# A change to a kernel

A Trainium2 kernel in raw Bass. Each change is traced through the code before it is run; then its result is given, and at the end why.

## The inputs

From the reference program:

~~~python
D_MODEL = 1024
BATCH = 1
SEQ = 512
DEPTH = 2
DEC_BATCH = 1
DEC_SEQ = 32
PAST_LEN = 256
CHUNK = 64
Q_BLOCK = 128
H_A = 4
D_A = D_MODEL // 16
DV_A = 2 * D_A
ATT_WIDTH = H_A * DV_A
H_M = 4
D_M = D_MODEL // 16
ML_WIDTH = H_M * D_M
CONV_CH = D_MODEL // 4
CONV_K = 3
MIX_WIDTH = ATT_WIDTH + ML_WIDTH + CONV_CH
H_X = 4
D_X = D_MODEL // H_X
N_MEM = 256
D_FF = -(-8 * D_MODEL // (3 * 256)) * 256
NUM_BUCKETS = 32
MAX_DISTANCE = 128
EPS = 1e-6
IN_WIDTHS = (H_A * 2 * D_A, H_A * 2 * D_A, H_A * DV_A, ML_WIDTH, ML_WIDTH, ML_WIDTH, ML_WIDTH, H_M, H_M, CONV_CH, CONV_CH, CONV_CH)
IN_COLS = sum(IN_WIDTHS)
kernel_name = 'hybrid_streaming_encoder_step'
~~~

The reference program's inputs, by name, type and shape:

~~~text
x_prompt: float32 [1, 512, 1024]
x_sample: float32 [1, 32, 1024]
mem_prompt: float32 [1, 256, 1024]
cache_att_k: float32 [2, 1, 256, 4, 128]
cache_att_v: float32 [2, 1, 256, 4, 128]
cache_mem_k: float32 [2, 1, 256, 4, 256]
cache_mem_v: float32 [2, 1, 256, 4, 256]
state_mlstm_C: float32 [2, 1, 4, 64, 64]
state_mlstm_n: float32 [2, 1, 4, 64]
state_mlstm_m: float32 [2, 1, 4]
state_conv: float32 [2, 1, 2, 256]
norm_mix: float32 [2, 1024]
w_in: float32 [2, 1024, 3336]
mlstm_gate_bias: float32 [2, 2, 4]
conv_w: float32 [2, 3, 256]
lambda_params: float32 [2, 4, 64]
norm_att_heads: float32 [2, 512]
norm_mlstm_heads: float32 [2, 256]
w_out: float32 [2, 1024, 1024]
norm_cross: float32 [2, 1024]
w_cq: float32 [2, 1024, 1024]
w_ck: float32 [2, 1024, 1024]
w_cv: float32 [2, 1024, 1024]
w_co: float32 [2, 1024, 1024]
norm_ffn: float32 [2, 1024]
w_gate: float32 [2, 1024, 2816]
w_up: float32 [2, 1024, 2816]
w_down: float32 [2, 2816, 1024]
rel_bias: float32 [32, 4]
norm_final: float32 [1024]
~~~

## The kernel

This version passes the check below. Parts that the changes do not touch are left out, as marked.

~~~python
import math
from contextlib import ExitStack
import concourse.bass as bass
import numpy as np
# ... lines 5 to 10 stand in the diff
P = 128
D = 1024
KT = D // P
SEQ, DEC, PAST, N_MEM = 512, 32, 256, 256
DEPTH = 2
T = SEQ + DEC
HALF = T // 2
HALVES = ((0, HALF), (HALF, T))
H_A, D_A, DV_A = 4, 64, 128
H_M, D_M, L_M = 4, 64, 64
# ... lines 21 to 27 left out
EPS = 1e-6
MASKED = -1e30
BIAS_SCALE = 8.0
NQ = SEQ // P
# ... lines 32 to 42 left out
FINISHED = (4, 5, 0, 1, 2, 3)
KORD = (0, 1, 4, 5, 6, 7, 2, 3)
C_ID, C_ANTI, C_BLK, C_MASK, C_SEL, C_CHUNK, C_HOT = 0, 128, 256, 384, 448, 704, 713
C_ALL = C_HOT + 640
RAW, LA = 3, 1
# ... lines 48 to 69 left out
def build_units():
    units, tiles, steps = [], [], []
    def tile(kind, j):
        if kind in ("ml", "gates", "o", "b", "c", "h", "qa", "ka", "va"):
            name, jj = (("mq", "mk", "mv")[j // 2], j % 2) if kind == "ml" else (kind, j)
            parts, m = [("w_in", 0, KT, OFF[name] + P * jj, 0)], 8 if kind == "gates" else P
        elif kind in ("down0", "down1"):
            f = int(kind[-1])
            parts, m = [("w_down", f * FFH, 6, P * j, 0), ("w_down", f * FFH + 6, FFH - 6, P * j, 6)], P
        else:
            parts, m = [("w_" + kind, 0, KT, P * j, 0)], P
        out = []
# ... lines 82 to 88 stand in the diff
    def weave(phases, fill):
        items = []
        for f in fill:
            items += [(f, 0)] if f[0] in ("ck", "cv") else [(f, 0), (f, 1)]
        made, done = {}, 0
        for n, (before, behind) in enumerate(phases):
            steps.extend(before)
            upto = round((n + 1) * len(items) / len(phases))
            for f, half in items[done:upto]:
                if half == 0:
                    made[f] = tile(*f)
                steps.append(made[f][half])
                if f[0] == "ck" and f[1] % 2:
                    steps.append(("mk_turn", f[1] // 2))
            done = upto
# ... lines 104 to 110 stand in the diff
        steps.extend(tile("ml", n))
        steps.extend(between[n])
    for n in range(2):
        steps.extend(tile("o", n))
# ... lines 115 to 147 left out
    def residual(kind, m0=0):
        for m in range(m0, KT):
            steps.extend(tile(kind, m))
            if m and kind != "down0":
                steps.append(("stat", (kind, m - 1)))
        if kind != "down0":
# ... lines 154 to 160 stand in the diff
        ph = []
        if 2 <= n < len(jobs) + 2:
            ph.append(("x_prob", jobs[n - 2]))
        if n >= 3 and jobs[n - 3][1] == NQ:
            ph += [("x_mix", (jobs[n - 3][0], 0)), ("x_mix", (jobs[n - 3][0], 1))]
# ... lines 166 to 172 left out
    steps.extend(tile("cq", 1))
    at = 0
    for h in range(H_X):
        n = (NQ + 1) if h < H_X - 1 else len(phases) - at
        weave(phases[at:at + n], CROSS_FILL[h])
# ... lines 178 to 184 stand in the diff
                steps.extend(tile("gate", f * FFH + m))
            steps.extend(tile("up", f * FFH + m))
# ... lines 187 to 196 stand in the diff
def job(j):
    return (NQ + 1) * j[0] + j[1]
class Plan:
    def __init__(self):
        self.units, self.tiles, self.steps = build_units()
        self.tile_of = {(k, j): (n, u) for n, (k, j, u) in enumerate(self.tiles)}
        self.slot_freed, freed = [], [0, 0]
        for n, (kind, _, _) in enumerate(self.tiles):
# ... lines 205 to 208 left out
        for kind, j in self.steps:
            self.filled_before[kind, j] = list(fills)
            for b in banks_of(kind, j):
# ... lines 212 to 218 stand in the diff
       "w_cv", "w_co", "norm_ffn", "w_gate", "w_up", "w_down", "rel_bias", "norm_final"]
OUTS = [("y_prompt", (1, SEQ, D)), ("y_sample", (1, DEC, D)),
        ("p_att_k", (DEPTH, 1, SEQ, H_A, 2 * D_A)), ("p_att_v", (DEPTH, 1, SEQ, H_A, DV_A)),
        ("p_mem_k", (DEPTH, 1, N_MEM, H_X, D_X)), ("p_mem_v", (DEPTH, 1, N_MEM, H_X, D_X)),
        ("p_mlstm_C", (DEPTH, 1, H_M, D_M, D_M)), ("p_mlstm_n", (DEPTH, 1, H_M, D_M)),
# ... lines 224 to 232 left out
def hybrid_streaming_encoder_step(nc, dram, out):
    ctx = ExitStack()
    with ctx:
        ctx.enter_context(nc.allow_non_contiguous_dma(reason="a few short rows of parameters and states"))
        def sb(name, shape, dt=F32):
            return ctx.enter_context(nc.sbuf_tensor(name, shape, dt))
        def sem(name):
            return ctx.enter_context(nc.semaphore(name))
        xT = sb("xT", [P, KT, T])
# ... lines 242 to 248 left out
        bias8 = sb("bias8", [P, H_A, SEQ])
        const = sb("const", [P, C_HOT])
        ones = sb("ones", [P, P])
# ... lines 252 to 259 stand in the diff
        gb = sb("gb", [H_M, 2])
        lam_c = sb("lam_c", [P, 2])
# ... lines 262 to 285 left out
        def region(name, shape, dt=F32, at=None):
# ... lines 287 to 360 left out
        y_st = region("y_st", [P, NQ + 1, D], at=0)
        y_tmp = region("y_tmp", [P, 2, T], at=(NQ + 1) * D)
        g_next, g_cross, g_ffn = par[:, 0:8], par[:, 8:16], par[:, 16:24]
        g_att, g_ml, w_conv = par[:, 24:28], par[:, 28:30], par[:, 30:36]
        def bank(name):
            return ctx.enter_context(nc.psum_tensor(name, [P, 512], F32))
        proj = [[bank(f"proj{s}{h}") for h in range(2)] for s in range(2)]
        wk = [bank(f"work{b}") for b in range(4)]
        raw_in = [sem(f"raw_in{r}") for r in range(RAW)]
        split_hi, split_lo = sem("split_hi"), sem("split_lo")
        unit_done = sem("unit_done")
        slot_free = [sem(f"slot_free{s}") for s in range(2)]
# ... lines 373 to 383 stand in the diff
        gate_in, gate_exp = sem("gate_in"), sem("gate_exp")
        diag_done, conv_done = sem("diag_done"), sem("conv_done")
        lam_sums, lam_exp, lam_done = sem("lam_sums"), sem("lam_exp"), sem("lam_done")
        ml_exp, ml_dec, ml_h = sem("ml_exp"), sem("ml_dec"), sem("ml_h")
        past_in = [sem(f"past_in{r}") for r in range(2)]
        a_neg, a_exp, a_ready = sem("a_neg"), sem("a_exp"), sem("a_ready")
        xmem_in = [sem(f"xmem_in{r}") for r in range(2)]
        x_negd, x_exp, x_ready, xo_hi_s = sem("x_negd"), sem("x_exp"), sem("x_ready"), sem("xo_hi_s")
        hid_in, g_act_s, hid_hi_s, hid_lo_s = (sem(n) for n in ("hid_in", "g_act_s", "hid_hi_s", "hid_lo_s"))
        k_stored, mk_stored, mv_stored = sem("k_stored"), sem("mk_stored"), sem("mv_stored")
# ... lines 394 to 400 stand in the diff
                own_act]
        units, tiles, steps = PLAN.units, PLAN.tiles, PLAN.steps
        def mixers_stored(e):
            e.wait_ge(stored, 16 * 10)
            e.wait_ge(k_stored, 32 * H_A)
            for r in range(2):
                e.wait_ge(v_stored[r], 32 * (H_A // 2))
        def head_tile(k):
            return att_o[:, k, :] if k < H_A else mq[:, k - H_A, 0:T] if k < 6 else oc[:, k - 6, :]
        def next_operand(name):
            return {"out": (g_cross, xg_hi, xg_lo), "co": (g_ffn, xg_hi, xg_lo), "down1": (g_next, xn_hi, xn_lo)}[name]
        def stat_at(j):
            return KT * ("out", "co", "down1").index(j[0]) + j[1]
        def splits_next(n, a, b):
            return b == units[n]["nk"] if (units[n]["kind"], units[n]["j"]) == ("out", 1) else a == 0
# ... lines 416 to 421 stand in the diff
            n = PLAN.tile_of[kind, j][0]
            e.wait_ge(slot_free[n % 2], PLAN.slot_freed[n])
        def bank_full(e, kind, j, b):
            e.wait_ge(full[b], PLAN.fills[kind, j, b])
        def bank_read(e, kind, j, b):
            e.wait_ge(free[b], PLAN.fills[kind, j, b])
        def banks_free(e, kind, j):
            for b in banks_of(kind, j):
                if PLAN.filled_before[kind, j][b]:
                    e.wait_ge(free[b], PLAN.filled_before[kind, j][b])
        p_const, p_x, p_m, p_row, p_hk = sem("p_const"), sem("p_x"), sem("p_m"), sem("p_row"), sem("p_hk")
        p_set, p_xs, p_xt, p_xc, p_sq, p_st = (sem(n) for n in ("p_set", "p_xs", "p_xt", "p_xc", "p_sq", "p_st"))
        p_mt, p_mh, p_ml, p_tr, p_tc, p_fg, p_bm, p_bc, p_gc, p_xh = (sem(n) for n in ("p_mt", "p_mh", "p_ml", "p_tr", "p_tc", "p_fg", "p_bm", "p_bc", "p_gc", "p_xh"))
        with nc.Block() as block:
            @block.sync
            def _(sp):
                sp.dma_start(const[:], dram["consts"][:, 0:C_HOT]).then_inc(p_const, 16)
                sp.dma_start(x_in[0:DEC, NQ, :], dram["x_sample"][0]).then_inc(p_x, 16)
                sp.dma_start(x_in[:, 0:NQ, :], dram["x_prompt"].rearrange("o (t p) d -> p (o t) d", p=P)).then_inc(p_x, 16)
                sp.dma_start(hot[:], dram["consts"][0:32, C_HOT:C_ALL]).then_inc(p_const, 16)
                sp.dma_start(rb[:], dram["rel_bias"]).then_inc(p_const, 16)
                sp.dma_start(g_in[:], dram["norm_mix"][0].rearrange("(k p) -> k p", p=P)).then_inc(p_const, 16)
                sp.dma_start(m_in[:], dram["mem_prompt"].rearrange("o (t p) d -> p (o t) d", p=P)).then_inc(p_m, 16)
                sp.wait_ge(p_tc, 2)
                sp.dma_start(dram["by_distance"], trow[:]).then_inc(p_row, 16)
                sp.wait_ge(p_row, 16)
                shifted = bass.AP(tensor=dram["by_distance"].tensor, offset=0, ap=[[1, P], [640, H_A], [1, SEQ]])
                sp.dma_start(hankel[:], shifted).then_inc(p_hk, 16)
            @block.tensor
            def _(pe):
                pe.wait_ge(p_const, 64)
                pe.wait_ge(p_x, 32)
                for k in range(KT):
                    last = nc.tensor.transpose(wk[0][:, DEC * k:DEC * k + DEC], x_in[0:DEC, NQ, P * k:P * k + P], ident[0:DEC, 0:DEC])
                last.then_inc(p_xs, 1)
                nc.tensor.transpose(wk[2][:, 0:KT], g_in[:], ident[0:KT, 0:KT]).then_inc(p_fg, 1)
                nc.tensor.matmul(wk[1][0:H_A, 0:512], rb[:], hot[:, 0:512], start=True, stop=True).then_inc(p_tr, 1)
                pe.wait_ge(p_tc, 1)
                nc.tensor.matmul(wk[1][0:H_A, 0:P], rb[:], hot[:, 512:640], start=True, stop=True).then_inc(p_tr, 1)
                for k in range(KT):
                    if k >= 2:
                        pe.wait_ge(p_xc, k - 1 + 1)
                    for t in range(NQ):
                        last = nc.tensor.transpose(proj[k % 2][0][:, P * t:P * t + P], x_in[:, t, P * k:P * k + P], ident)
                    last.then_inc(p_xt, 1)
                pe.wait_ge(p_m, 16)
                for k in range(KT):
                    if k >= 2:
                        pe.wait_ge(p_ml, k - 1)
                    for t in range(2):
                        last = nc.tensor.transpose(proj[k % 2][1][:, P * t:P * t + P], m_in[:, t, P * k:P * k + P], ident)
                    last.then_inc(p_mt, 1)
                pe.wait_ge(p_hk, 16)
                for h in range(H_A):
                    pe.wait_ge(p_xc, KT + 1)
                    if h >= 2:
                        pe.wait_ge(p_bc, h - 1)
                    nc.tensor.matmul(proj[h % 2][0][:], const[:, C_ANTI:C_ANTI + P], hankel[:, h, :], start=True, stop=True).then_inc(p_bm, 1)
            @block.scalar
            def _(act):
                for k in range(KT):
                    act.wait_ge(p_xc, k + 2)
                    if k == 0:
                        nc.scalar.activation(ssum[:], xT[:, k, :], ACT.Square).then_inc(p_sq, 1)
                    else:
                        if k >= 3:
                            act.wait_ge(p_st, k - 2)
                        nc.scalar.activation(sq[:, k % 2, :], xT[:, k, :], ACT.Square).then_inc(p_sq, 1)
                    if k == 0:
                        act.wait_ge(p_gc, 1)
                    nc.scalar.activation(xn_hi[:, k, :], xT[:, k, :], ACT.Copy, scale=g_first[:, k:k + 1]).then_inc(p_xh, 1)
                for k in range(KT):
                    act.wait_ge(p_mt, k + 1)
                    nc.scalar.activation(mem_hi[:, k, :], proj[k % 2][1][:, 0:N_MEM], ACT.Copy).then_inc(p_mh, 1)
            @block.vector
            def _(dve):
# ... lines 498 to 504 stand in the diff
                dve.wait_ge(p_tr, 1)
                nc.vector.tensor_copy(trow[:, 0:512], wk[1][0:H_A, 0:512]).then_inc(p_tc, 1)
                dve.wait_ge(p_tr, 2)
                nc.vector.tensor_copy(trow[:, 512:640], wk[1][0:H_A, 0:P]).then_inc(p_tc, 1)
                dve.wait_ge(p_fg, 1)
                nc.vector.tensor_copy(g_first[:], wk[2][:, 0:KT]).then_inc(p_gc, 1)
                dve.wait_ge(p_gc, 1)
                for k in range(KT + 1):
                    if k < KT:
                        dve.wait_ge(p_xt, k + 1)
                        nc.vector.tensor_copy(xT[:, k, 0:SEQ], proj[k % 2][0][:]).then_inc(p_xc, 1)
                    if k:
                        n = k - 1
                        dve.wait_ge(p_xh, n + 1)
                        nc.vector.scalar_tensor_tensor(out=xn_lo[:, n, :], in0=xT[:, n, :], scalar=g_first[:, n:n + 1],
                                                       in1=xn_hi[:, n, :].bitcast(F32), op0=ALU.mult, op1=ALU.subtract)
                        if n:
                            if n >= 2:
                                dve.wait_ge(p_st, n - 1)
                            nc.vector.tensor_tensor(ssum[:], ssum[:], sq[:, n % 2, :], ALU.add).then_inc(p_st, 1)
                for k in range(KT):
                    dve.wait_ge(p_mh, k + 1)
                    nc.vector.tensor_tensor(mem_lo[:, k, :], proj[k % 2][1][:, 0:N_MEM], mem_hi[:, k, :].bitcast(F32), ALU.subtract).then_inc(p_ml, 1)
                for h in range(H_A):
                    dve.wait_ge(p_bm, h + 1)
                    nc.vector.tensor_scalar(bias8[:, h, :], proj[h % 2][0][:], BIAS_SCALE, None, ALU.mult).then_inc(p_bc, 1)
                dve.wait_ge(p_bc, H_A)
                nc.vector.memset(bias8[0:64, :, SEQ - 64:SEQ], MASKED)
        nc.all_engine_barrier()
        with nc.Fori(0, DEPTH) as L:
            with nc.Block() as block:
                @block.sync
                def _(sp):
# ... lines 538 to 605 left out
                                tile_read(sp, "cv", KT - 1)
                                tile_read(sp, "cv", KT - 2)
# ... lines 608 to 646 left out
                def _(pe):
                    mm, tp = nc.tensor.matmul, nc.tensor.transpose
# ... lines 649 to 668 left out
                    def project(n, k_from, k_to):
                        u = units[n]
                        kind, t = u["kind"], u["tile"]
# ... lines 672 to 698 left out
                        if k_to == u["nk"]:
                            last.then_inc(unit_done, 1)
                    for kind, j in steps:
                        banks_free(pe, kind, j)
                        if kind == "unit":
                            project(*j)
# ... lines 705 to 715 stand in the diff
                            mm(wk[1][0:1, 64:64 + HC], rows[:, 6, 63:64], ident[0:HC, 0:HC], start=True, stop=True).then_inc(full[1], 1)
                        elif kind == "rows_carry":
                            pe.wait_ge(carry_done, 1)
                            mm(wk[2][0:HC, 0:1], rown[0:1, 0:HC], one_t[0:1, 0:1], start=True, stop=True).then_inc(full[2], 1)
                        elif kind == "rows_turn":
                            pe.wait_ge(gate_exp, 3)
                            tp(wk[0][0:L_M, 0:HC], rows[:, 4, :], ident[0:HC, 0:HC])
                            tp(wk[0][0:L_M, 64:64 + HC], rows[:, 11, :], ident[0:HC, 0:HC]).then_inc(full[0], 1)
# ... lines 724 to 808 left out
                        elif kind == "a_score":
                            (h, i), r = j, j[0] % 2
                            m, q0, nk = att_shape(i)
# ... lines 812 to 822 left out
                        elif kind == "a_prob":
                            (h, i) = j
                            m, q0, nk = att_shape(i)
# ... lines 826 to 830 left out
                        elif kind == "a_mix":
                            (h, i), r = j, j[0] % 2
                            m, q0, nk = att_shape(i)
# ... lines 834 to 841 left out
                            last.then_inc(full[3], 1)
                        elif kind == "mk_turn":
                            tile_read(pe, "ck", 2 * j)
                            tile_read(pe, "ck", 2 * j + 1)
                            for tt in range(2):
                                for d in range(2):
                                    o = P * (2 * tt + d)
                                    last = tp(wk[3][:, o:o + P], mkT[:, 2 * j + d, P * tt:P * tt + P], ident)
# ... lines 850 to 858 stand in the diff
                                for tt in range(2):
                                    o = N_MEM * d + P * tt
                                    last = tp(wk[3][:, o:o + P], xk_raw[:, j % 2, tt, P * d:P * d + P], ident)
                            last.then_inc(full[3], 1)
                        elif kind == "x_score":
                            (h, i), r = j, j[0] % 2
                            m, q0, _ = att_shape(i)
                            tile_read(pe, "cq", 2 * h)
                            tile_read(pe, "cq", 2 * h + 1)
# ... lines 868 to 872 left out
                            last.then_inc(full[job(j) % 2], 1)
# ... lines 874 to 891 left out
                def _(act):
                    af = nc.scalar.activation
                    own = [0]
                    def settle(ins):
                        own[0] += 1
                        ins.then_inc(own_act, 1)
                        act.wait_ge(own_act, own[0])
# ... lines 899 to 912 left out
                    def evacuate(n):
# ... lines 914 to 917 left out
                        if kind == "ck":
                            act.wait_ge(unit_done, n + 1)
                            af(mkT[:, j, :], proj[u["slot"]][0][:, 0:N_MEM], ACT.Copy).then_inc(slot_free[u["slot"]], 1)
                        elif kind == "cv":
                            act.wait_ge(unit_done, n + 1)
                            for tt in range(2):
                                af(mv[:, tt, P * j:P * j + P], proj[u["slot"]][tt][:, 0:P], ACT.Copy).then_inc(slot_free[u["slot"]], 1)
                        elif (kind, j) == ("o", 1):
                            tile_read(act, "o", 0)
                            tile_read(act, "o", 1)
                            af(mo[:], mo[:], ACT.Sigmoid).then_inc(o_sig, 1)
                        elif kind == "gate":
                            if j == 0:
                                memory_stored(act)
                            tile_read(act, "gate", j)
                            af(g_act[:, j % 2, :], g_act[:, j % 2, :], ACT.Silu).then_inc(g_act_s, 1)
                        elif kind == "up":
                            act.wait_ge(hid_in, j + 1)
# ... lines 936 to 946 stand in the diff
                            if splits_next(n, a, b):
                                split(n + LA)
# ... lines 949 to 962 stand in the diff
                                    act.wait_ge(sq_added, (KT - 1) * (q // KT) + max(k - 2, 0))
                                af(sq[:, k % 2, :], xT[:, k, :], ACT.Square).then_inc(sq_ready, 1)
                            af(hi[:, k, :], xT[:, k, :], ACT.Copy, scale=g[:, k:k + 1]).then_inc(xg_hi_s, 1)
                        elif kind == "rows_scan":
                            act.wait_ge(ls_in, 1)
                            settle(af(rows[:, 2, :], rows[:, 2, :], ACT.Exp))
                            af(rows[:, 2, :], rows[:, 2, :], ACT.Ln, bias=one_t[0:HC, :]).then_inc(ls_out, 1)
                        elif kind == "rows_carry":
                            act.wait_ge(gate_in, 1)
                            af(rows[:, 9, :], rows[:, 7, :], ACT.Exp, bias=m36[:], scale=-1.0).then_inc(gate_exp, 1)
                            af(rows[:, 10, :], rows[:, 8, :], ACT.Exp, scale=-1.0).then_inc(gate_exp, 1)
                            af(rows[:, 11, :], rows[:, 4, :], ACT.Exp, bias=rows[:, 12, 63:64]).then_inc(gate_exp, 1)
                        elif kind == "lam":
                            act.wait_ge(lam_sums, 1)
                            af(lam_s[:], lam_s[:], ACT.Exp).then_inc(lam_exp, 1)
# ... lines 978 to 1003 left out
                        elif kind == "a_score":
                            m, q0, nk = att_shape(j[1])
# ... lines 1006 to 1010 left out
                        elif kind == "a_prob":
                            (h, i) = j
                            m, q0, nk = att_shape(i)
# ... lines 1014 to 1017 left out
                            if i < NQ:
                                af(aT[:, p2, 0:nk], wk[2][:, 0:nk], ACT.Copy).then_inc(free[2], 1)
                            else:
                                af(aT[:, p2, 0:2 * DEC], wk[2][:, 0:2 * DEC], ACT.Copy)
                                af(aT[0:DEC, p2, 2 * DEC:3 * DEC], wk[2][0:DEC, 2 * DEC:3 * DEC], ACT.Copy).then_inc(free[2], 1)
                        elif kind == "a_mix":
                            (h, i) = j
                            m, q0, nk = att_shape(i)
                            bank_full(act, kind, j, 3)
                            af(att_o[:, h, q0:q0 + m], wk[3][:, 0:m], ACT.Copy).then_inc(free[3], 1)
# ... lines 1028 to 1045 stand in the diff
                            act.wait_ge(x_negd, n + 1)
                            if n >= 3:
                                bank_full(act, "x_prob", divmod(n - 3, NQ + 1), 2)
                            af(xp[0:m, r, :], wk[n % 2][0:m, 0:N_MEM], ACT.Exp, bias=x_neg[0:m, r:r + 1], scale=D_X ** -0.5,
                               accum_out=x_sum[0:m, r:r + 1]).then_inc(free[n % 2], 1)
                        elif kind == "x_prob":
                            (h, i) = j
                            m, q0, _ = att_shape(i)
# ... lines 1054 to 1056 left out
                            af(pT[:, h % 2, :, q0:q0 + m], wk[2][:, 0:2 * m].rearrange("p (t m) -> p t m", t=2), ACT.Copy).then_inc(free[2], 1)
# ... lines 1058 to 1066 left out
                def _(dve):
                    v = nc.vector
                    own = [0]
                    def settle(ins):
                        own[0] += 1
                        ins.then_inc(own_dve, 1)
                        dve.wait_ge(own_dve, own[0])
# ... lines 1074 to 1084 left out
                                v.tensor_tensor(w_lo[:, s, 0:u["nk"], :], raw[:, r, 0:u["nk"], :],
                                                w_hi[:, s, 0:u["nk"], :].bitcast(F32), ALU.subtract).then_inc(split_lo, 1)
                    def evacuate(n):
# ... lines 1088 to 1107 left out
                            tile_read(dve, "gates", 0)
# ... lines 1109 to 1148 left out
                        elif kind == "b":
# ... lines 1150 to 1152 left out
                            v.tensor_tensor(oc[:, j, SEQ:T], ybuf[:, SEQ + 2:T + 2], proj[s][1][:, k:HALF], ALU.mult).then_inc(slot_free[s], 1)
                            v.tensor_copy(u_out[:, j, 1, :], ubuf[:, T + 2:T + 4]).then_inc(conv_done, 1)
                        elif kind in ("out", "co", "down0", "down1"):
                            for h, (a, b) in enumerate(HALVES):
                                v.tensor_tensor(xT[:, j, a:b], xT[:, j, a:b], proj[s][h][:, 0:HALF], ALU.add).then_inc(slot_free[s], 1)
# ... lines 1158 to 1161 left out
                        elif kind == "up":
                            scaled(hid[:, j % 2, :])
                            tile_read(dve, "up", j)
                            dve.wait_ge(g_act_s, j + 1)
# ... lines 1166 to 1181 stand in the diff
                        if kind == "unit":
                            n, a, b = j
                            if splits_next(n, a, b):
                                split(n + LA)
                            if b == units[n]["nk"]:
                                evacuate(n)
                        elif kind == "pads":
# ... lines 1189 to 1192 left out
                            v.memset(mk[:, :, T:TM], 0.0)
                            v.memset(mvv[:, :, T:TM], 0.0).then_inc(pads_set, 1)
                        elif kind == "params":
# ... lines 1196 to 1215 stand in the diff
                                                   op0=ALU.mult, op1=ALU.min).then_inc(ls_in, 1)
                            dve.wait_ge(ls_out, 1)
                            settle(v.scalar_tensor_tensor(out=rows[:, 3, :], in0=rows[:, 1, :], scalar=0.0, in1=rows[:, 2, :],
# ... lines 1219 to 1354 left out
                        elif kind == "a_score":
                            (h, i), n = j, job(j)
                            m, q0, nk = att_shape(i)
# ... lines 1358 to 1370 left out
                        elif kind == "a_soft":
                            m, q0, nk = att_shape(j[1])
# ... lines 1373 to 1377 left out
                            v.scalar_tensor_tensor(out=s_a[0:m, p2, 0, 0:nk], in0=s_a[0:m, p2, 0, 0:nk], scalar=s_rec[0:m, p2, 0:1],
                                                   in1=s_a[0:m, p2, 1, 0:nk], op0=ALU.mult, op1=ALU.add).then_inc(a_ready, 1)
                        elif kind == "mk_turn":
                            if j:
                                dve.wait_ge(mk_stored, 16 * j)
# ... lines 1383 to 1394 stand in the diff
                        elif kind == "x_keys":
                            bank_full(dve, kind, j, 3)
                            v.tensor_copy(xkT[:, j % 2], wk[3][:].rearrange("p (d t) -> p d t", d=2)).then_inc(free[3], 1)
# ... lines 1398 to 1407 left out
                        elif kind == "x_mix":
                            k = 2 * j[0] + j[1]
                            dve.wait_ge(xo_hi_s, 2 * k + 1)
                            v.tensor_tensor(xn_lo[:, k, 0:SEQ], wk[3][:, 0:SEQ], xn_hi[:, k, 0:SEQ].bitcast(F32), ALU.subtract).then_inc(free[3], 1)
                            dve.wait_ge(xo_hi_s, 2 * k + 2)
                            v.tensor_tensor(xn_lo[:, k, SEQ:T], wk[2][:, 0:DEC], xn_hi[:, k, SEQ:T].bitcast(F32), ALU.subtract).then_inc(free[2], 1)
# ... lines 1414 to 1464 stand in the diff
    nc = bacc.Bacc("TRN2", target_bir_lowering=False, num_devices=1)
    arrays, dram, out = {}, {}, {}
# ... lines 1467 to 1473 left out
    for name, shape in OUTS:
# ... lines 1475 to 1478 left out
~~~

## The check

Each version is built for the chip and then run in the instruction-level simulator with its race detector on. The run must end, and the outputs must be finite and agree with the reference within bounds. A version can fail by a data race, a semaphore race, a deadlock, NaN or inf, wrong values, a read of memory that it has not written, or a refusal by the build. The simulator fills memory that was never written with NaN and refuses most reads of bytes that still belong to an earlier tile. The race detector takes semaphore waits and drains, with what follows from them, as order. Queue order serves between TensorE's matmuls and transposes, except in the row-tile case below; on another engine it does not order a compute instruction's write after an earlier compute instruction's read, whatever the distance. It also counts as data races, when nothing orders them, two engines on one PSUM bank and 32-partition quadrant, reads included; two matmuls from different row tiles of one tiling mode into one bank and quadrant; and two Pool instructions in which different Q7 cores both read or both write the same 16 partitions, the cores being counted from each operand's start partition. A wait on an engine's compute instruction covers its earlier compute instructions. Most reads of SBUF or PSUM bytes last written under another tensor's name are refused, padding included.

## Change 1, to the kernel above

~~~diff
--- before.py
+++ after.py
@@ -5,6 +5,7 @@
 from concourse import mybir
 F32 = mybir.dt.float32
 F32R = mybir.dt.float32r
+I32 = mybir.dt.int32
 ALU = mybir.AluOpType
 ACT = mybir.ActivationFunctionType
 AX = mybir.AxisListType
@@ -82,7 +83,8 @@
         for n, (w, r0, nk, c0, k0) in enumerate(parts):
             units.append(dict(w=w, r0=r0, nk=nk, c0=c0, m=m, k0=k0, tile=len(tiles), slot=len(tiles) % 2,
                               first=n == 0, last=n == len(parts) - 1, kind=kind, j=j))
-            cut = [0, nk] if kind in ("ck", "cv", "down0", "down1") else [0, KT - 1, KT] if (kind, j) in (("out", 0), ("out", 1)) else [0, nk // 2, nk]
+            cut = [0, nk] if kind in ("ck", "cv", "down0", "down1") else [0, KT - 1, KT] if (kind, j) in (("out", 0), ("out", 1)) else \
+                [0, 2, 5, KT] if (kind, j) in (("gates", 0), ("cq", 0), ("gate", 0)) else [0, nk // 2, nk]
             out += [("unit", (len(units) - 1, a, b)) for a, b in zip(cut, cut[1:])]
         tiles.append((kind, j, len(units) - 1))
         return out
@@ -104,7 +106,7 @@
             steps.extend(behind)
     steps.append(("pads", 0))
     gates = tile("gates", 0)
-    steps.extend([gates[0], ("norm", 0), gates[1]])
+    steps.extend([gates[0], ("norm_sum", 0), gates[1], ("norm", 0), gates[2]])
     between = {0: [("params", 0)], 1: [("rows_scan", 0)], 2: [("rows_last", 0)], 3: [("rows_carry", 0)],
                4: [("rows_turn", 0)], 5: [("lam", 0)]}
     for n in range(6):
@@ -154,7 +156,7 @@
             steps.append(("stat", (kind, KT - 1)))
     residual("out", 2)
     q0 = tile("cq", 0)
-    steps.extend([q0[0], ("norm", 1), q0[1]])
+    steps.extend([q0[0], ("norm_sum", 1), q0[1], ("norm", 1), q0[2]])
     jobs = [(h, i) for h in range(H_X) for i in range(NQ + 1)]
     phases = []
     for n in range(len(jobs) + 3):
@@ -178,7 +180,7 @@
         at += n
     residual("co")
     g0 = tile("gate", 0)
-    steps.extend([g0[0], ("norm", 2), g0[1]])
+    steps.extend([g0[0], ("norm_sum", 2), g0[1], ("norm", 2), g0[2]])
     for f in range(2):
         for m in range(FFH):
             if f or m:
@@ -187,10 +189,10 @@
         residual(f"down{f}")
     return units, tiles, steps
 def banks_of(kind, j):
-    banks = {"params": (0,), "norm": (2, 3), "rows_last": (1,), "rows_carry": (2,), "rows_turn": (0,),
+    banks = {"params": (0,), "norm_sum": (2,), "norm": (2, 3), "rows_last": (1,), "rows_carry": (2,), "rows_turn": (0,),
              "ml_score": (0, 1, 2, 3), "ml_turn": (0, 1, 2, 3), "ml_state": (0, 1, 2, 3), "ml_floor": (0,),
              "ml_out": (0, 1, 2, 3), "a_turn": (0, 1, 2, 3), "a_score": (0, 1), "a_prob": (2,), "a_mix": (3,),
-             "mk_turn": (3,), "f_sum": (2, 3), "x_keys": (3,), "x_prob": (2,), "x_mix": (2, 3)}
+             "mk_turn": (3,), "f_sum": (2,), "f_scale": (2, 3), "x_keys": (3,), "x_prob": (2,), "x_mix": (2, 3)}
     if kind == "x_score":
         return (job(j) % 2,)
     return banks.get(kind, ())
@@ -212,7 +214,7 @@
                 fills[b] += 1
                 self.fills[kind, j, b] = fills[b]
 PLAN = Plan()
-SUMS = [step for step in PLAN.steps if step[0] in ("norm", "f_sum")]
+SUMS = [step for step in PLAN.steps if step[0] in ("norm_sum", "f_sum")]
 INS = ["x_prompt", "x_sample", "mem_prompt", "cache_att_k", "cache_att_v", "cache_mem_k", "cache_mem_v",
        "state_mlstm_C", "state_mlstm_n", "state_mlstm_m", "state_conv", "norm_mix", "w_in", "mlstm_gate_bias",
        "conv_w", "lambda_params", "norm_att_heads", "norm_mlstm_heads", "w_out", "norm_cross", "w_cq", "w_ck",
@@ -252,8 +254,8 @@
         sq = sb("sq", [P, 2, T])
         ssum = sb("ssum", [P, T])
         rstd = sb("rstd", [P, T])
+        ms, ms_work, root = sb("ms", [P, 2 * (NQ + 1)]), sb("ms_work", [P, 2 * (NQ + 1)]), sb("root", [P, 2 * (NQ + 1)])
         par = sb("par", [P, 36])
-        eps_t = sb("eps_t", [P, 1])
         ident = const[:, C_ID:C_ID + P]
         blk_ones = const[:, C_BLK:C_BLK + P]
         par_in = sb("par_in", [36, P])
@@ -373,11 +375,11 @@
         full = [sem(f"full{b}") for b in range(4)]
         free = [sem(f"free{b}") for b in range(4)]
         params_in, bias_in, rows_spread = sem("params_in"), sem("bias_in"), sem("rows_spread")
-        guess_ready = sem("guess_ready")
+        root_ready = sem("root_ready")
         xn_hi_s, xn_lo_s = sem("xn_hi_s"), sem("xn_lo_s")
         xg_hi_s, xg_lo_s = sem("xg_hi_s"), sem("xg_lo_s")
         sq_ready, sq_added = sem("sq_ready"), sem("sq_added")
-        head_sq, head_normed = sem("head_sq"), sem("head_normed")
+        head_sq = sem("head_sq")
         pads_set, o_sig, biased = sem("pads_set"), sem("o_sig"), sem("biased")
         ls_in, ls_out = sem("ls_in"), sem("ls_out")
         scan_done, carry_done = sem("scan_done"), sem("carry_done")
@@ -394,7 +396,7 @@
         v_stored = [sem(f"v_stored{r}") for r in range(2)]
         stored = sem("stored")
         own_dve, own_act = sem("own_dve"), sem("own_act")
-        sems = [*raw_in, split_hi, split_lo, unit_done, *slot_free, *full, *free, params_in, bias_in, rows_spread, guess_ready, xn_hi_s, xn_lo_s, xg_hi_s, xg_lo_s, sq_ready, sq_added, head_sq, head_normed, pads_set,
+        sems = [*raw_in, split_hi, split_lo, unit_done, *slot_free, *full, *free, params_in, bias_in, rows_spread, root_ready, xn_hi_s, xn_lo_s, xg_hi_s, xg_lo_s, sq_ready, sq_added, head_sq, pads_set,
                 o_sig, biased, ls_in, ls_out, scan_done, carry_done, gate_in, gate_exp, diag_done, conv_done, lam_sums,
                 lam_exp, lam_done, ml_exp, ml_dec, ml_h, *past_in, a_neg, a_exp, a_ready, *xmem_in, x_negd, x_exp, x_ready,
                 xo_hi_s, hid_in, g_act_s, hid_hi_s, hid_lo_s, k_stored, mk_stored, mv_stored, *v_stored, stored, own_dve,
@@ -416,6 +418,19 @@
         def memory_stored(e):
             e.wait_ge(mk_stored, 16 * H_X)
             e.wait_ge(mv_stored, 16)
+        def token_sums(pe, bank, x, columns):
+            n = columns.shape[-1]
+            for t in range(NQ):
+                nc.tensor.matmul(bank[:, n * t:n * t + n], x[:, P * t:P * t + P], columns, start=True, stop=True)
+            return nc.tensor.matmul(bank[0:DEC, n * NQ:n * NQ + n], x[:, SEQ:T], columns, start=True, stop=True)
+        def inverse_root(v, settle, n):
+            x, w, r = ms[:, 0:n], ms_work[:, 0:n], root[:, 0:n]
+            settle(v.tensor_scalar(w.bitcast(I32), x.bitcast(I32), 1, None, ALU.logical_shift_right))
+            settle(v.tensor_scalar(r.bitcast(I32), w.bitcast(I32), -1, 0x5F3759DF, ALU.mult, ALU.add))
+            for _ in range(3):
+                settle(v.tensor_tensor(w, x, r, ALU.mult))
+                settle(v.scalar_tensor_tensor(out=w, in0=w, scalar=-0.5, in1=r, op0=ALU.mult, op1=ALU.mult))
+                settle(v.scalar_tensor_tensor(out=r, in0=w, scalar=1.5, in1=r, op0=ALU.add, op1=ALU.mult))
         def tile_full(e, kind, j):
             e.wait_ge(unit_done, PLAN.tile_of[kind, j][1] + 1)
         def tile_read(e, kind, j):
@@ -498,7 +513,7 @@
                 nc.vector.memset(ones[:], 1.0).then_inc(p_set, 1)
                 nc.vector.memset(w_hi[:, 0, :, 0:P].bitcast(F32), 0.0)
                 nc.vector.memset(w_lo[:, 0, :, 0:P].bitcast(F32), 0.0)
-                nc.vector.memset(eps_t[:], EPS)
+                nc.vector.memset(ms[:], 1.0)
                 nc.vector.memset(one_t[:], 1.0)
                 dve.wait_ge(p_xs, 1)
                 nc.vector.tensor_copy(xT[:, :, SEQ:T], wk[0][:, 0:KT * DEC].rearrange("p (k t) -> p k t", k=KT)).then_inc(p_xc, 1)
@@ -705,11 +720,20 @@
                         elif kind == "params":
                             pe.wait_ge(params_in, 16 * 13)
                             tp(wk[0][:, 0:36], par_in[:], ident[0:36, 0:36]).then_inc(full[0], 1)
-                        elif kind == "norm":
+                        elif kind == "norm_sum":
                             if j:
                                 pe.wait_ge(sq_added, (KT - 1) * j)
-                            for h, (a, b) in enumerate(HALVES):
-                                mm(wk[2 + h][:, 0:HALF], ones[:], ssum[:, a:b], start=True, stop=True).then_inc(full[2 + h], 1)
+                            token_sums(pe, wk[2], ssum, ones[:, 0:1]).then_inc(full[2], 1)
+                        elif kind in ("norm", "f_scale"):
+                            pe.wait_ge(root_ready, SUMS.index(("norm_sum" if kind == "norm" else "f_sum", j)) + 1)
+                            heads = 2 if kind == "f_scale" and j >= H_A else 1
+                            r = root[:, 0:(NQ + 1) * heads].rearrange("p (t h) -> p t h", h=heads)
+                            width = P // heads
+                            mm(wk[2][:, 0:DEC], r[0:DEC, NQ, :, None].broadcast_to([DEC, heads, width]), ident[0:DEC, 0:DEC],
+                               start=True, stop=True).then_inc(full[2], 1)
+                            for t in range(NQ):
+                                last = mm(wk[3][:, P * t:P * t + P], r[:, t, :, None].broadcast_to([P, heads, width]), ident, start=True, stop=True)
+                            last.then_inc(full[3], 1)
                         elif kind == "rows_last":
                             pe.wait_ge(scan_done, 1)
                             mm(wk[1][0:1, 0:HC], rows[:, 3, 63:64], ident[0:HC, 0:HC], start=True, stop=True)
@@ -850,9 +874,7 @@
                             last.then_inc(full[3], 1)
                         elif kind == "f_sum":
                             pe.wait_ge(head_sq, FINISHED.index(j) + 1)
-                            for h, (a, b) in enumerate(HALVES):
-                                mm(wk[2 + h][:, 0:HALF], ones[:] if j < H_A else blk_ones, sq[:, 0, a:b],
-                                   start=True, stop=True).then_inc(full[2 + h], 1)
+                            token_sums(pe, wk[2], sq[:, 0, :], ones[:, 0:1] if j < H_A else const[:, C_BLK:C_BLK + P:D_M]).then_inc(full[2], 1)
                         elif kind == "x_keys":
                             pe.wait_ge(xmem_in[j % 2], 32 * (j // 2 + 1))
                             for d in range(2):
@@ -936,11 +958,6 @@
                             af(hid_hi[:, j % FFH, :], hid[:, j % 2, :], ACT.Copy).then_inc(hid_hi_s, 1)
                     for n in range(LA):
                         split(n)
-                    def guess(kind, j, r):
-                        for b in (2, 3):
-                            bank_read(act, kind, j, b)
-                        settle(af(r, sq[:, 0, :], ACT.Ln))
-                        af(r, r, ACT.Exp, scale=-0.5).then_inc(guess_ready, 1)
                     for kind, j in steps:
                         if kind == "unit":
                             n, a, b = j
@@ -949,14 +966,17 @@
                             if b == units[n]["nk"]:
                                 evacuate(n)
                         elif kind == "norm":
-                            guess(kind, j, rstd[:])
+                            bank_full(act, kind, j, 2)
+                            af(rstd[:, SEQ:T], wk[2][:, 0:DEC], ACT.Copy).then_inc(free[2], 1)
+                            bank_full(act, kind, j, 3)
+                            af(rstd[:, 0:SEQ], wk[3][:], ACT.Copy).then_inc(free[3], 1)
                         elif kind == "stat":
                             (name, k), g, hi, q = j, *next_operand(j[0])[:2], stat_at(j)
                             tile_read(act, *j)
                             if j == ("out", 0):
                                 mixers_stored(act)
                             if k == 0:
-                                bank_read(act, "norm", q // KT, 3)
+                                bank_full(act, "norm_sum", q // KT, 2)
                                 af(ssum[:], xT[:, k, :], ACT.Square).then_inc(sq_ready, 1)
                             else:
                                 if k >= 3 or q >= KT:
@@ -1028,18 +1048,20 @@
                         elif kind == "f_square":
                             n = FINISHED.index(j)
                             if n:
-                                act.wait_ge(head_normed, n)
+                                bank_full(act, "f_sum", FINISHED[n - 1], 2)
                             if j < H_A:
                                 bank_read(act, "a_mix", (j, NQ), 3)
                             else:
                                 act.wait_ge(ml_h, j - 3)
                             af(sq[:, 0, :], head_tile(j), ACT.Square).then_inc(head_sq, 1)
-                        elif kind == "f_sum":
-                            guess(kind, j, sq[:, 1, :])
                         elif kind == "f_split":
                             if j == KORD[0]:
                                 tile_full(act, "va", H_A - 1)
-                            act.wait_ge(head_normed, FINISHED.index(j) + 1) if j < 6 else act.wait_ge(conv_done, 2)
+                            if j < 6:
+                                bank_read(act, "f_scale", j, 2)
+                                bank_read(act, "f_scale", j, 3)
+                            else:
+                                act.wait_ge(conv_done, 2)
                             af(xn_hi[:, j, :], head_tile(j), ACT.Copy).then_inc(xn_hi_s, 1)
                         elif kind == "x_score":
                             m, n, r = att_shape(j[1])[0], job(j), job(j) % 3
@@ -1166,16 +1188,14 @@
                             v.tensor_tensor(hid[:, j % 2, :], hid[:, j % 2, :], g_act[:, j % 2, :], ALU.mult).then_inc(hid_in, 1)
                             dve.wait_ge(hid_hi_s, j + 1)
                             v.tensor_tensor(hid_lo[:, j % FFH, :], hid[:, j % 2, :], hid_hi[:, j % FFH, :].bitcast(F32), ALU.subtract).then_inc(hid_lo_s, 1)
-                    def mean_squares(kind, j, width):
-                        for h, (a, b) in enumerate(HALVES):
-                            bank_full(dve, kind, j, 2 + h)
-                            v.tensor_scalar(sq[:, 0, a:b], wk[2 + h][:, 0:HALF], 1.0 / width, EPS, ALU.mult, ALU.add).then_inc(free[2 + h], 1)
-                            bank_read(dve, kind, j, 2 + h)
-                    def refine(kind, j, r):
-                        dve.wait_ge(guess_ready, SUMS.index((kind, j)) + 1)
-                        settle(v.tensor_tensor(sq[:, 0, :], sq[:, 0, :], r, ALU.mult))
-                        settle(v.scalar_tensor_tensor(out=sq[:, 0, :], in0=sq[:, 0, :], scalar=-0.5, in1=r, op0=ALU.mult, op1=ALU.mult))
-                        return v.scalar_tensor_tensor(out=r, in0=sq[:, 0, :], scalar=1.5, in1=r, op0=ALU.add, op1=ALU.mult)
+                    def roots(kind, j, width, heads):
+                        n = (NQ + 1) * heads
+                        m = n - heads
+                        v.tensor_scalar(ms[:, 0:m], wk[2][:, 0:m], 1.0 / width, EPS, ALU.mult, ALU.add)
+                        v.tensor_scalar(ms[0:DEC, m:n], wk[2][0:DEC, m:n], 1.0 / width, EPS, ALU.mult, ALU.add).then_inc(free[2], 1)
+                        bank_read(dve, kind, j, 2)
+                        inverse_root(v, settle, n)
+                        dve.sem_inc(root_ready, 1)
                     for n in range(LA):
                         split(n)
                     for kind, j in steps:
@@ -1196,20 +1216,24 @@
                             bank_full(dve, kind, j, 0)
                             v.tensor_copy(par[:], wk[0][:, 0:36]).then_inc(free[0], 1)
                             bank_read(dve, kind, j, 0)
+                        elif kind == "norm_sum":
+                            bank_full(dve, kind, j, 2)
+                            roots(kind, j, D, 1)
                         elif kind == "norm":
-                            mean_squares(kind, j, D)
-                            settle(refine(kind, j, rstd[:]))
+                            bank_read(dve, kind, j, 2)
+                            bank_read(dve, kind, j, 3)
                         elif kind == "stat":
                             (name, k), (g, hi, lo), q = j, next_operand(j[0]), stat_at(j)
                             if j == ("out", 0):
                                 mixers_stored(dve)
+                            if k:
+                                dve.wait_ge(sq_ready, q + 1)
+                                if k >= 2:
+                                    dve.wait_ge(sq_added, (KT - 1) * (q // KT) + k - 1)
+                                v.tensor_tensor(ssum[:], ssum[:], sq[:, k % 2, :], ALU.add).then_inc(sq_added, 1)
                             dve.wait_ge(xg_hi_s, q + 1)
                             v.scalar_tensor_tensor(out=lo[:, k, :], in0=xT[:, k, :], scalar=g[:, k:k + 1], in1=hi[:, k, :].bitcast(F32),
                                                    op0=ALU.mult, op1=ALU.subtract).then_inc(xg_lo_s, 1)
-                            if k:
-                                if k >= 2:
-                                    dve.wait_ge(sq_added, (KT - 1) * (q // KT) + k - 1)
-                                v.tensor_tensor(ssum[:], ssum[:], sq[:, k % 2, :], ALU.add).then_inc(sq_added, 1)
                         elif kind == "rows_scan":
                             dve.wait_ge(rows_spread, 16 * 2 * H_M)
                             v.scalar_tensor_tensor(out=rows[:, 2, :], in0=rows[:, 1, :], scalar=-1.0, in1=rows[:, 1, :],
@@ -1383,12 +1407,14 @@
                             bank_full(dve, kind, j, 3)
                             v.tensor_copy(mk_st[:], wk[3][:].rearrange("p (t d) -> p t d", t=2)).then_inc(free[3], 1)
                         elif kind == "f_sum":
-                            mean_squares(kind, j, DV_A if j < H_A else D_M)
+                            bank_full(dve, kind, j, 2)
+                            roots(kind, j, DV_A if j < H_A else D_M, 1 if j < H_A else 2)
                         elif kind == "f_scale":
                             g = g_att[:, j:j + 1] if j < H_A else g_ml[:, j - H_A:j - H_A + 1]
-                            settle(refine("f_sum", j, sq[:, 1, :]))
-                            v.scalar_tensor_tensor(out=head_tile(j), in0=head_tile(j), scalar=g, in1=sq[:, 1, :],
-                                                   op0=ALU.mult, op1=ALU.mult).then_inc(head_normed, 1)
+                            for b, (c0, c1) in ((2, (SEQ, T)), (3, (0, SEQ))):
+                                bank_full(dve, kind, j, b)
+                                x = head_tile(j)[:, c0:c1]
+                                v.scalar_tensor_tensor(out=x, in0=x, scalar=g, in1=wk[b][:, 0:c1 - c0], op0=ALU.mult, op1=ALU.mult).then_inc(free[b], 1)
                         elif kind == "f_split":
                             dve.wait_ge(xn_hi_s, KORD.index(j) + 1)
                             v.tensor_tensor(xn_lo[:, j, :], head_tile(j), xn_hi[:, j, :].bitcast(F32), ALU.subtract).then_inc(xn_lo_s, 1)
@@ -1414,51 +1440,52 @@
             for s in sems:
                 nc.gpsimd.sem_clear(s)
             nc.all_engine_barrier()
-        e_sum, e_sd, e_rs, e_n, e_t, e_y, e_ys, e_out = (sem(n) for n in ("e_sum", "e_sd", "e_rs", "e_n", "e_t", "e_y", "e_ys", "e_out"))
+        names = ("e_sum", "e_own", "e_root", "e_xg", "e_t", "e_y", "e_out")
+        e_sum, e_own, e_root, e_xg, e_t, e_y, e_out = (sem(n) for n in names)
         with nc.Block() as block:
             @block.scalar
             def _(act):
-                act.wait_ge(e_sum, 1)
-                for h, (a, b) in enumerate(HALVES):
-                    nc.scalar.activation(rstd[:, a:b], wk[2 + h][:, 0:HALF], ACT.Sqrt, bias=eps_t[:], scale=1.0 / D).then_inc(e_sd, 1)
-                for k in range(KT):
-                    act.wait_ge(e_t, k + 1)
-                    nc.scalar.activation(y_st[0:DEC, NQ, P * k:P * k + P], wk[k % 2][0:DEC, 0:P], ACT.Copy).then_inc(e_ys, 1)
-            @block.vector
-            def _(dve):
-                dve.wait_ge(e_sd, 2)
-                nc.vector.reciprocal(rstd[:], rstd[:]).then_inc(e_rs, 1)
-                dve.wait_ge(e_rs, 1)
                 for k in range(KT):
                     if k >= 2:
-                        dve.wait_ge(e_t, k - 1)
-                    nc.vector.scalar_tensor_tensor(out=y_tmp[:, k % 2, :], in0=xT[:, k, :], scalar=g_next[:, k:k + 1], in1=rstd[:],
-                                                   op0=ALU.mult, op1=ALU.mult).then_inc(e_n, 1)
-                    if k >= 1:
-                        dve.wait_ge(e_t, k)
-                        nc.vector.tensor_copy(y_st[:, 0:NQ, P * k - P:P * k], proj[(k - 1) % 2][0][:].rearrange("p (t d) -> p t d", t=NQ)).then_inc(e_y, 1)
-                dve.wait_ge(e_t, KT)
-                nc.vector.tensor_copy(y_st[:, 0:NQ, D - P:D], proj[(KT - 1) % 2][0][:].rearrange("p (t d) -> p t d", t=NQ)).then_inc(e_y, 1)
+                        act.wait_ge(e_t, k - 1)
+                    nc.scalar.activation(y_tmp[:, k % 2, :], xT[:, k, :], ACT.Copy, scale=g_next[:, k:k + 1]).then_inc(e_xg, 1)
             @block.tensor
             def _(pe):
-                for h, (a, b) in enumerate(HALVES):
-                    last = nc.tensor.matmul(wk[2 + h][:, 0:HALF], ones[:], ssum[:, a:b], start=True, stop=True)
-                last.then_inc(e_sum, 1)
+                token_sums(pe, wk[2], ssum, ones[:, 0:1]).then_inc(e_sum, 1)
                 for k in range(KT):
-                    pe.wait_ge(e_n, k + 1)
+                    pe.wait_ge(e_xg, k + 1)
                     if k >= 2:
                         pe.wait_ge(e_y, k - 1)
-                        pe.wait_ge(e_ys, k - 1)
                     for t in range(NQ):
                         nc.tensor.transpose(proj[k % 2][0][:, P * t:P * t + P], y_tmp[:, k % 2, P * t:P * t + P], ident)
                     nc.tensor.transpose(wk[k % 2][0:DEC, 0:P], y_tmp[:, k % 2, SEQ:T], ident).then_inc(e_t, 1)
+            @block.vector
+            def _(dve):
+                v = nc.vector
+                own = [0]
+                def settle(ins):
+                    own[0] += 1
+                    ins.then_inc(e_own, 1)
+                    dve.wait_ge(e_own, own[0])
+                dve.wait_ge(e_sum, 1)
+                n = NQ + 1
+                v.tensor_scalar(ms[:, 0:NQ], wk[2][:, 0:NQ], 1.0 / D, EPS, ALU.mult, ALU.add)
+                settle(v.tensor_scalar(ms[0:DEC, NQ:n], wk[2][0:DEC, NQ:n], 1.0 / D, EPS, ALU.mult, ALU.add))
+                inverse_root(v, settle, n)
+                for k in range(KT):
+                    dve.wait_ge(e_t, k + 1)
+                    c = slice(P * k, P * k + P)
+                    v.tensor_scalar(y_st[0:DEC, NQ, c], wk[k % 2][0:DEC, 0:P], root[0:DEC, NQ:n], None, ALU.mult)
+                    v.tensor_tensor(y_st[:, 0:NQ, c], proj[k % 2][0][:].rearrange("p (t d) -> p t d", t=NQ),
+                                    root[:, 0:NQ, None].broadcast_to([P, NQ, P]), ALU.mult).then_inc(e_y, 1)
             @block.sync
             def _(sp):
-                sp.wait_ge(e_y, KT)
-                sp.wait_ge(e_ys, KT)
-                sp.dma_start(out["y_prompt"].rearrange("o (t p) d -> p (o t) d", p=P), y_st[:, 0:NQ, :]).then_inc(e_out, 16)
-                sp.dma_start(out["y_sample"][0], y_st[0:DEC, NQ, :]).then_inc(e_out, 16)
-                sp.wait_ge(e_out, 32)
+                for n in range(2):
+                    sp.wait_ge(e_y, KT // 2 * (n + 1))
+                    c = slice(D // 2 * n, D // 2 * (n + 1))
+                    sp.dma_start(out["y_prompt"].rearrange("o (t p) d -> p (o t) d", p=P)[:, :, c], y_st[:, 0:NQ, c]).then_inc(e_out, 16)
+                    sp.dma_start(out["y_sample"][0][:, c], y_st[0:DEC, NQ, c]).then_inc(e_out, 16)
+                sp.wait_ge(e_out, 64)
 def kernel(**inputs):
     import concourse.bacc as bacc
     from concourse.bass_utils import run_bass_kernel_spmd
~~~

### Trace

1. Diff hunks in order.
- `I32` is added.
- `cut` gives `("gates",0)`, `("cq",0)` and `("gate",0)` three pieces, [0,2,5,8].
- The three openings become piece, `norm_sum`, piece, `norm`, piece.
- `banks_of`: `norm_sum` and `f_sum` use bank 2; `norm` and `f_scale` use banks 2 and 3. `SUMS` now lists `norm_sum` and `f_sum`.
- `ms`, `ms_work`, `root` [128,10] come in; `eps_t`, `guess_ready`, `head_normed` go; `root_ready` is added and is in `sems`.
- `token_sums` and `inverse_root` are new; the prologue memsets `ms` to 1.0.
- PE: token-major sums, then broadcast matmuls for `norm` and `f_scale`.
- ACT: `guess` is removed; `norm` copies banks 2 and 3 to `rstd`; waits change in `stat`, `f_square`, `f_split`.
- DVE: `roots`; the add in `stat` moves ahead of `lo`; `f_scale` reads PSUM.
- Epilogue: ACT scales by `g_next`, PE transposes, DVE multiplies by `root`, SP stores two halves.

2. Pieces. nk is 8 for the three tiles, so `gates[0..2]`, `q0[0..2]` and `g0[0..2]` are all issued and cover k 0–1, 2–4, 5–7. `weave` indexes only 0 and 1, but these tiles are issued by their own lines. `splits_next` still fires once (a == 0) and `evacuate` once (b == 8). The body of `project` is left out.

3. `token_sums`. For t=0..3, lhsT is `x[:,128t:128t+128]` and rhs is [128,n], so out is [128 tokens,n] at columns n·t. The last writes partitions 0–31 at columns 4n to 5n. Every matmul is `start=True`: does a later one destroy an earlier one? The PSUM page of the Trainium skill says `first_mm` clears bits and not data over the bank, and nothing accumulates later, so columns 0..n-1 keep their sums. For heads 2, `const[:, 256:384:64]` is block columns 0 and 64, one indicator per head.

4. `roots`. n=5, m=4, or n=10, m=8. `ms[:,0:m]` and `ms[0:32,m:n]` are written from written PSUM only. `inverse_root` reads all 128 partitions of columns 0..n-1: who wrote rows 32–127 of the last columns? The memset, 1.0; later, column 4 holds finite values left by a two-head sum. No NaN arises. The two writes are covered by the `free[2]` increment on the second and `bank_read(dve, kind, j, 2)`; each later instruction is settled.

5. Numbers of the root. The shift is on raw bits. The second op is arithmetic on int32: is fp32 internal compute a fault? x>>1 is near 5e8 and the constant near 1.6e9, so rounding is at most about 64 units in the bit pattern, about 1e-5 relative in the guess. The steps give w=x·r, w=-0.5·w·r, r=(w+1.5)·r, which is Newton; a 3.4% guess falls to about 2e-3, 5e-6, then fp32 rounding.

6. `dve.sem_inc(root_ready, 1)` is a sequencer instruction, which may fire before datapath work completes. Here the preceding `settle` has made DVE wait `own_dve` for the last root write, so the increment follows completion. PE waits `SUMS.index(...)+1`; DVE increments once per sum in step order, so the counts agree.

7. Broadcast. `r[0:DEC,NQ,:,None].broadcast_to([32,heads,width])` against `ident[0:32,0:32]` gives out[c,t]=r[t,head(c)], [128,32]. Prompt tiles give 4×128 columns in bank 3. Rows 32–127 of the NQ column are excluded. Both operands are fp32, with a zero free step on the stationary side; the Trainium skill does not forbid that step, so builder acceptance is a residual risk.

8. Bank traffic of `norm`. Bank 2 is filled by `norm_sum` and read by DVE (`free[2]`); PE `norm` is held by `banks_free` to that count, refills 2 and fills 3; ACT waits `full` for each and increments `free[2]`, `free[3]`; DVE waits both. No two engines share a bank at once, and increments from the two engines are serialised by the fills.

9. `rstd` WAR: ACT writes it after `full`, from PE after `root_ready`, from DVE after `roots`. DVE's earlier `rstd` readers precede that settled wait. Between `norm_sum` and `norm` only an inner piece runs, with no `evacuate`. DVE readers afterwards follow `bank_read(dve, kind, j, 3)`.

10. `root` WAR. Can a later `roots` write while PE still reads? For `norm`, DVE's two `bank_read` waits imply PE finished. For `f_scale`, DVE waits `bank_full` on 2 and 3. Is `f_scale` n before `f_sum` n+1 in the steps, whose list is left out? In the earlier version `f_square` n+1 waited `head_normed` n+1 from DVE's `f_scale` n; the other order would have locked DVE at `f_sum` n+1. So the order holds.

11. Removed waits. `f_square` waited `head_normed`; it now waits `full[2]` of the previous `f_sum`, the sole reader of what `f_square` writes to `sq[:,0,:]` now that `mean_squares` and `refine` are gone. `f_split` waits both `free` counts of `f_scale`, so both column ranges of `head_tile` are written. DVE's `f_split` follows through `xn_hi_s`. In-place `f_scale` follows ACT's square through `head_sq`, PE, `root_ready` and `full`.

12. `stat`. k=0: ACT overwrites `ssum` after `norm_sum`'s fill of bank 2, meaning PE has read it; PE itself waited `sq_added` ≥ 7j, so DVE's adds are done. k=1: DVE waits `sq_ready` ≥ q+1, covering both ACT squares. k=2: `sq_added` ≥ 7·(q//8)+1. k=7: ≥ 7·(q//8)+6, met by the add at k=6. ACT at k waits k-2 adds, which free its `sq` slot. For `out`, k=1 and 2 have no such wait; `tile_read(act, *j)` passes through PE's `out` units, later than the last `f_sum`. `lo` still waits `xg_hi_s`.

13. Deadlock: new waits refer to the same or earlier steps: PE `f_scale` to DVE's `f_sum`, ACT `f_split` to DVE's `f_scale`. No cycle shows. Uses of `eps_t` or `head_normed` in omitted lines cannot be seen.

14. Operand rules: `f_scale` has one PSUM tensor and SBUF `x`; the epilogue `tensor_tensor` has PSUM and an SBUF broadcast. No Pool or DMA touches PSUM. The new space is about 120 bytes per partition.

15. Epilogue. k=0,1: ACT writes `y_tmp` slots 0, 1; PE waits `e_xg` 1, 2. k=2: ACT waits `e_t` 1, PE `e_y` 1, whose increment is on DVE's last reader and covers the `wk` read before it. k=7: `e_t` 6, `e_y` 6, `e_t` 8. `ms` and `root` are settled by `e_own`. DVE reads bank 2 while PE uses banks 0, 1 and `proj`. SP waits `e_y` 4 and 8, storing disjoint halves; four stores give 64, the only `e_out` wait. `y_tmp` is fully written by ACT before PE reads it.

16. Weighing. The riskiest new access is `root`, rewritten by DVE and read by PE; it closes with `bank_full(dve, kind, j, b)` in `f_scale` and the `bank_read` pair in `norm`. What remains is builder acceptance of the broadcast stationary operand and the integer immediates, and omitted lines. The forecast is a pass.

Verdict before the run: it passes the check (chance of passing: 77 in 100).

### Result

The version was refused by the build.

~~~text
AssertionError: matmul: the stationary operand (lhsT) lowers to [[10, 32], [1, 1], [0, 128]], which must be a [K, M] pattern with exactly one free dimension (got 3 dims including the partition dim); slice or rearrange lhsT so its free dims merge (the compiler back end: "RHS AP can only have one free dimension")
  line 1503, in kernel: hybrid_streaming_encoder_step(nc, dram, out)
  line 661, in hybrid_streaming_encoder_step: @block.tensor
  line 732, in _: mm(wk[2][:, 0:DEC], r[0:DEC, NQ, :, None].broadcast_to([DEC, heads, width]), ident[0:DEC, 0:DEC],
~~~

## Trying a fix

The message says that the stationary operand of the first `mm` in the `norm`/`f_scale` branch lowers to `[[10, 32], [1, 1], [0, 128]]`: `root`'s row of 10 over 32 partitions, one head, then 128 repeats. The new `r[0:DEC, NQ, :, None].broadcast_to([DEC, heads, width])` keeps the head dimension beside the repeated one, and a stationary operand may have only one free dimension. The prompt `mm` over `r[:, t, :, None]` has the same slip. With two heads the dimensions are `[1, 2]` and `[0, 64]`, which no slice can merge. A repair can give each head its own matmul: one column of `root` repeated `width` times, written to that head's output partitions. Dropping only the size-1 dimension would leave `f_scale` for heads 4 and 5 refused.

~~~diff
--- before.py
+++ after.py
@@ -728,10 +728,15 @@
                             pe.wait_ge(root_ready, SUMS.index(("norm_sum" if kind == "norm" else "f_sum", j)) + 1)
                             heads = 2 if kind == "f_scale" and j >= H_A else 1
-                            r = root[:, 0:(NQ + 1) * heads].rearrange("p (t h) -> p t h", h=heads)
                             width = P // heads
-                            mm(wk[2][:, 0:DEC], r[0:DEC, NQ, :, None].broadcast_to([DEC, heads, width]), ident[0:DEC, 0:DEC],
-                               start=True, stop=True).then_inc(full[2], 1)
+                            for g in range(heads):
+                                c = NQ * heads + g
+                                last = mm(wk[2][width * g:width * g + width, 0:DEC], root[0:DEC, c:c + 1].broadcast_to([DEC, width]),
+                                          ident[0:DEC, 0:DEC], start=True, stop=True)
+                            last.then_inc(full[2], 1)
                             for t in range(NQ):
-                                last = mm(wk[3][:, P * t:P * t + P], r[:, t, :, None].broadcast_to([P, heads, width]), ident, start=True, stop=True)
+                                for g in range(heads):
+                                    c = t * heads + g
+                                    last = mm(wk[3][width * g:width * g + width, P * t:P * t + P], root[:, c:c + 1].broadcast_to([P, width]),
+                                              ident, start=True, stop=True)
                             last.then_inc(full[3], 1)
                         elif kind == "rows_last":
~~~

Each stationary operand becomes one partition dimension and one zero-step dimension of 128 or 64, so the named assertion should hold. The two heads write partitions 0-63 and 64-127, separate quadrants, so neither `start=True` touches the other's sums, and each of `full[2]` and `full[3]` still rises once. What remains is the acceptance of the zero step, the output starting at partition 64, and the untried integer instructions and `dve.sem_inc`, which this early refusal may hide. Chance of passing: 66 in 100.

The patched version passed the check.

The run confirms that one column of `root` repeated `width` times is accepted as a stationary operand, zero step included, and that the outputs agree with the reference; the patched version was not run on a chip. The patch cures the fault and adds no wait. It gives up the single matmul for both heads: `f_scale` of heads 4 and 5 now issues two per tile. The two loops were not tested alone. A matmul for each head is one repair, not the only possible one: the repeated columns written out side by side in SBUF would also give a stationary operand with one free dimension. That was not tried.

## Why change 1 failed

The rule is that `lhsT` must be a [K, M] pattern with exactly one free dimension. It comes from the builder's message, which counts a kept size-1 dimension like any other.

Before the change, the `norm` and `f_sum` matmuls met it with plain two-dimensional operands, `ones[:]` or `blk_ones`.

On a chip. The build refuses this version, so no program exists and nothing reaches a chip.

The trace in hindsight. Step 7 went wrong. It wrote `broadcast_to([32,heads,width])` and then asked about "a zero free step on the stationary side", which was harmless: the patched version keeps it. The dimension count was not examined.

The printed code was enough to show it. The `rearrange` splits the columns of `root` into t and h, the index `NQ` or `t` removes only t, and `None` adds a dimension behind h.

Step 14, on operand rules, covered the vector operands but no matmul operand. Step 16 named "builder acceptance of the broadcast stationary operand" as remaining, yet ranked `root` reuse as the riskiest access and forecast a pass.

To carry over. When a change builds a matmul's `lhsT` by `rearrange`, a `None` index or `broadcast_to`, write out the [step, count] pairs that it lowers to and check that exactly one free dimension remains, counting a kept size-1 dimension.
